# A change to a kernel

A Trainium2 kernel in raw Bass. Each change is traced through the code before it is run; then its result is given, and at the end why.

## The inputs

From the reference program:

~~~python
D_MODEL = 1024
BATCH = 1
SEQ = 1024
DEPTH = 2
CTX_LEN = 256
GRID_W = 64
NORM_EPS = 1e-6
N_MOD = 6
MIX_WIDTH = D_MODEL
SC_WIDTH = MIX_WIDTH // 2
SC_CONV = 3
SC_PAD_LEFT = 1
GLA_HEADS = 4
GLA_VALUE = MIX_WIDTH // 2
GLA_DV = GLA_VALUE // GLA_HEADS
GLA_DK = GLA_DV // 2
GLA_KEY = GLA_HEADS * GLA_DK
GLA_RANK = 16
GLA_TAU = 16.0
GLA_CHUNK = 64
EVEN_SIZES = (SC_WIDTH, SC_WIDTH, SC_WIDTH, GLA_KEY, GLA_VALUE)
EVEN_KV_SIZES = (GLA_KEY, GLA_VALUE, GLA_RANK, GLA_RANK)
EVEN_KV_START = 3 * SC_WIDTH + GLA_KEY + GLA_VALUE
EVEN_IN = EVEN_KV_START + GLA_KEY + GLA_VALUE + 2 * GLA_RANK
EVEN_OUT = SC_WIDTH + GLA_VALUE
LRU_WIDTH = MIX_WIDTH // 2
LRU_HEADS = 4
LRU_HEAD_DIM = LRU_WIDTH // LRU_HEADS
LRU_CONV = 4
LRU_PAD_LEFT = 2
LRU_C = 8.0
SG_WIDTH = MIX_WIDTH // 2
SG_GROUPS = 4
SG_GROUP_DIM = SG_WIDTH // SG_GROUPS
SG_CHUNK = 128
ODD_SIZES = (LRU_WIDTH, LRU_WIDTH, SG_WIDTH, SG_WIDTH)
ODD_IN = 2 * LRU_WIDTH + 2 * SG_WIDTH
N_EXPERTS = 16
~~~

The reference program's inputs, by name, type and shape:

~~~text
x: float32 [1, 1024, 1024]
c: float32 [1, 1024]
ctx: float32 [1, 256, 1024]
c_ctx: float32 [1024]
ada_w: float32 [2, 1024, 6144]
ada_b: float32 [2, 6144]
norm_mix_g: float32 [2, 1024]
norm_ffn_g: float32 [2, 1024]
norm_final_g: float32 [1024]
ev_w_in: float32 [1, 1024, 3104]
ev_conv_w: float32 [1, 3, 512]
ev_conv_b: float32 [1, 512]
ev_decay_up: float32 [1, 2, 16, 256]
ev_decay_b: float32 [1, 2, 256]
ev_norm_g: float32 [1, 512]
ev_w_out: float32 [1, 1024, 1024]
od_w_in: float32 [1, 1024, 2048]
od_conv_w: float32 [1, 4, 512]
od_conv_b: float32 [1, 512]
od_gate_a_w: float32 [1, 2, 4, 128, 128]
od_gate_a_b: float32 [1, 2, 512]
od_gate_x_w: float32 [1, 2, 4, 128, 128]
od_gate_x_b: float32 [1, 2, 512]
od_lambda: float32 [1, 2, 512]
od_sg_norm_g: float32 [1, 512]
od_sg_w: float32 [1, 4, 128, 128]
od_sg_b: float32 [1, 4, 128]
od_w_out: float32 [1, 1024, 1024]
moe_router: float32 [2, 1024, 16]
moe_w_gate: float32 [2, 16, 1024, 1024]
moe_w_up: float32 [2, 16, 1024, 1024]
moe_w_down: float32 [2, 16, 1024, 1024]
~~~

## The kernel

This version passes the check below. Parts that the changes do not touch are left out, as marked.

~~~python
from contextlib import ExitStack
import concourse.bass as bass
from concourse import mybir
F32 = mybir.dt.float32
F32R = mybir.dt.float32r
U32 = mybir.dt.uint32
ALU = mybir.AluOpType
ACT = mybir.ActivationFunctionType
AXX = mybir.AxisListType.X
P = 128
D = 1024
KC = D // P
# ... lines 13 to 15 left out
T = NT * P
LAT = TL * P
CTX = TC * P
BANK = 512
# ... lines 20 to 28 left out
NE = 16
CAPL = 2 * LAT // NE
CAPC = 2 * CTX // NE
# ... lines 32 to 44 left out
def build(nc, I, out):
    ctx = ExitStack()
    with ctx:
# ... lines 48 to 55 left out
        ident = sb("ident", P)
# ... lines 57 to 62 left out
        bc, bc_r = sb_twice("bc", 4 * D)
# ... lines 64 to 84 left out
        gcolT = sb("gcolT", 48)
# ... lines 86 to 89 left out
        R_C, R_Cr = sb_twice("R_C", KC * T)
# ... lines 91 to 119 left out
        XB = [R_W[:, 8192 + D * i:8192 + D * (i + 1)] for i in range(2)]
# ... lines 121 to 123 left out
        cathi = [R_Mr[:, 12288 + D * i:12288 + D * (i + 1)].rearrange("p (k t) -> p k t", k=KC) for i in range(2)]
        hN = [[region[:, a + D * i:a + D * (i + 1)].rearrange("p (k t) -> p k t", k=KC) for i in range(2)]
# ... lines 126 to 141 left out
        uS = [R_H[:, 8192:9216], R_H[:, 9216:10240], R_C[:, 8192:9216], R_C[:, 9216:10240]]
        affT = R_M[:, 14336:14336 + LAT // 2]
        raw = [R_M[:, UNIT * s:UNIT * (s + 1)] for s in range(7)] + [R_H[:, 0:UNIT]]
        wlo = [R_Hr[:, UNIT * s:UNIT * (s + 1)] for s in range(1, 5)]
        whi = [R_Wr[:, UNIT * s:UNIT * (s + 1)] for s in range(4)]
        xhi = [bc_r[:, D * i:D * (i + 1)].rearrange("p (k t) -> p k t", k=KC) for i in range(2)]
        hidh = R_Mr[:, 14336:15360].rearrange("p (k t) -> p k t", k=KC)
        xT = [R_C[:, 1280 * i:1280 * (i + 1)].rearrange("p (k c) -> p k c", k=KC) for i in range(2)]
# ... lines 150 to 155 stand in the diff
        silx = R_C[:, 6400:6912]
        hidc = R_C[:, 6912:7424]
        outc = R_C[:, 7424:8448]
        tkv = R_C[:, 9472:9600]
        tki = R_C[:, 9600:9728].bitcast(U32)
        tmo = R_C[:, 8448:9472]
        sil, hid, eout = XB[0], XB[1], XN
        FB = [R_M[:, D * t:D * (t + 1)] for t in range(TL)]
        ps = ctx.enter_context(nc.psum_tensor("ps", [P, 8, BANK], F32))
        def wide(s, n):
            return ps[:, 3 * s:3 * s + 3, :].rearrange("p b n -> p (b n)")[:, 0:n]
        xres = nc.dram_tensor("xres", [T, D], F32).ap()
        spill = nc.dram_tensor("spill", [P, KC * T], F32).ap()
        xnd = nc.dram_tensor("xnd", [T, D], F32).ap()
        gate_dram = nc.dram_tensor("gate_dram", [6, D], F32).ap()
# ... lines 171 to 295 left out
        raw_slot_loaded = [sem(f"raw_slot_loaded{i}") for i in range(8)]
        unit_high_done = sem("unit_high_done")
        unit_low_done = sem("unit_low_done")
        expert_unit_used = sem("expert_unit_used")
        context_matrix_done = sem("context_matrix_done")
# ... lines 301 to 314 left out
        context_gate_half_copied = sem("context_gate_half_copied")
        context_gate_summed = sem("context_gate_summed")
        context_silu_done = sem("context_silu_done")
        context_up_half_copied = sem("context_up_half_copied")
        context_up_summed = sem("context_up_summed")
        context_down_half_copied = sem("context_down_half_copied")
        context_down_summed = sem("context_down_summed")
        hidden_transposed = sem("hidden_transposed")
        hidden_low_done = sem("hidden_low_done")
        hidden_high_done = sem("hidden_high_done")
        expert_rows_done = sem("expert_rows_done")
        context_expert_rows_done = sem("context_expert_rows_done")
        rows_scattered = sem("rows_scattered")
        context_rows_scattered = sem("context_rows_scattered")
# ... lines 329 to 388 left out
        for i, (name, _, _) in enumerate(units):
# ... lines 390 to 397 left out
        def ada(pe, i):
# ... lines 399 to 401 left out
            if i < N_FIRST:
                w = ada_slot[i % 7]
                pe.wait_ge(raw_slot_loaded[i % 7], 16 * (i // 7 + 1))
# ... lines 405 to 433 left out
        def norm_transposes(pe, n, bank, last):
            pe.wait_ge(tile_normed, n + 1)
            if last is not None:
                pe.wait_ge(h_written_by_vector, last + 1)
                pe.wait_ge(h_written_by_scalar, last + 1)
# ... lines 439 to 448 left out
        def job(pe, j, u, beside=None):
# ... lines 450 to 454 left out
            for part, (c0, cn) in enumerate(SPLIT):
# ... lines 456 to 462 left out
                if part < 2 and beside is not None:
                    what, at = gap_ada(beside, part)
# ... lines 465 to 487 left out
        def v_tile(pe, x, t, s):
            vh, vl = pair_of(high_at, s), pair_of(raw_at, s)
            o = ps[:, 6 + x % 2, 0:256].rearrange("p (u n) -> p u n", u=2)
            for k in range(KC):
                xh, xl = tokens_of(R_Hr, k, t * P, P), tokens_of(R_Cr, k, t * P, P)
# ... lines 493 to 496 left out
        def pe_start(pe):
# ... lines 498 to 500 left out
            pe.transpose(ps[:, 7, P:P + 96], adab_row[0:96, :], ident[0:96, 0:96]).then_inc(vectors_transposed, 1)
# ... lines 502 to 628 left out
        def pe_wout(pe, l):
# ... lines 630 to 640 left out
            for i in range(nt + 3):
                if i < nt:
# ... lines 643 to 651 left out
                    for k in range(KC):
# ... lines 653 to 657 left out
                        for c in range(2):
                            o, cs = ps[:, 4 + 2 * (i % 2) + c, :], slice(c * BANK, (c + 1) * BANK)
                            xh, xl = cathi[i % 2][:, k, :], catlo[l][:, k, i * P:(i + 1) * P]
# ... lines 661 to 682 left out
                if i >= 3:
# ... lines 684 to 687 left out
                    pe.transpose(ps[0:NE, 3, 0:P], sm[:, 32 * (t % 2):32 * (t % 2) + NE], ident[:, :]).then_inc(affinities_transposed, 1)
# ... lines 689 to 691 left out
            pe.transpose(ps[:, 3, 0:ne], tkf[0:ne, :], ident[0:ne, 0:ne]).then_inc(ranked_transposed, 1)
# ... lines 693 to 702 left out
        def act_blocks(act, n, l, t, bank):
# ... lines 704 to 706 left out
            for k in range(KC // 2, KC):
                sc_, sh_ = columns(l, 1, k, t)
# ... lines 709 to 711 left out
        def dve_blocks(dve, n, l, t, bank):
# ... lines 713 to 715 left out
            for k in range(KC // 2):
                sc_, sh_ = columns(l, 1, k, t)
# ... lines 718 to 721 left out
        def act_normed_out(act, n, t, bank):
            act.wait_ge(normed_transposed, n + 1)
            nc.scalar.copy(tile_of(R_C, 4, t), ps[:, bank + 1, :].rearrange("p (k t) -> p k t", k=4)).then_inc(
                h_written_by_scalar, 1)
        def dve_normed_out(dve, n, t, bank):
            dve.wait_ge(normed_transposed, n + 1)
            nc.vector.tensor_copy(tile_of(R_C, 0, t), ps[:, bank, :].rearrange("p (k t) -> p k t", k=4)).then_inc(
                h_written_by_vector, 1)
        MODULATED = [(c0, cn, k) for c0, cn in SPLIT for k in range(KC)]
        def act_h_high(act, l, n0):
# ... lines 732 to 735 left out
            for c0, cn, k in MODULATED:
                sc_, sh_ = columns(l, 0, k, c0 // P)
                nc.scalar.activation(tokens_of(R_Hr, k, c0, cn), tokens_of(R_C, k, c0, cn), ACT.Identity,
                                     bias=sh_, scale=sc_).then_inc(h_high_done, 1)
        def dve_h_low(dve, own, l):
            done = len(MODULATED) * l
            last = None
            for i, (c0, cn, k) in enumerate(MODULATED):
                sc_, sh_ = columns(l, 0, k, c0 // P)
                x = tokens_of(R_C, k, c0, cn)
                dve.wait_ge(h_high_done, done + i + 1)
                full = own.mark(nc.vector.tensor_scalar(x, x, sc_, sh_, ALU.mult, ALU.add))
                if last is not None:
                    dve_h_rest(dve, *last)
                last = (full, c0, cn, k)
            dve_h_rest(dve, *last)
        def dve_h_rest(dve, full, c0, cn, k):
            dve.wait_ge(vector_own, full)
            nc.vector.tensor_tensor(tokens_of(R_Cr, k, c0, cn), tokens_of(R_C, k, c0, cn), tokens_of(R_Hr, k, c0, cn),
                                    ALU.subtract).then_inc(h_low_done, 1)
        def act_weight_high(act, u):
            act.wait_ge(unit_loaded[slot_of[u]], 16 * n_in_slot[u])
            nc.scalar.copy(whigh[slot_of[u]], wraw[slot_of[u]]).then_inc(weight_high_done, 1)
# ... lines 759 to 778 left out
        def dve_ada_columns(dve, a):
# ... lines 780 to 784 left out
            for w in range(2):
                src = columns_.rearrange("p (j q r) -> p r q j", j=4, q=4)[:, w]
# ... lines 787 to 823 left out
        def dve_decay_in(dve, pd):
            j = job_at[("dec", pd, False)]
            dve.wait_ge(job_done, j + 1)
            nc.vector.tensor_scalar(BX[:, pd, :], wide(j % 2, T), vcol[:, VEC["decay_b"] + pd:VEC["decay_b"] + pd + 1],
                                    None, ALU.add).then_inc(job_emptied_by_vector, 1)
# ... lines 829 to 1020 left out
        def load_gate_rows(sp, l):
            sp.wait_ge(gate_rows_stored, 64 if l == 0 else 96)
            for m, (l_, row, _, _) in enumerate(GATE_ROWS):
                if l_ == l:
                    sp.dma_start(bc[:, row * D:(row + 1) * D], gate_dram[m].partition_broadcast(P)).then_inc(gate_rows_loaded, 16)
# ... lines 1026 to 1029 left out
        def act_weights_high(act, l, c):
# ... lines 1031 to 1039 left out
            nc.scalar.copy(whi_out[:, 2 * c:2 * c + 2, :], wout[:, 2 * c:2 * c + 2, :]).then_inc(wout_high_done, 1)
# ... lines 1041 to 1066 left out
        def dve_wout(dve, own, l):
# ... lines 1068 to 1075 left out
            for i in range(nt + 3):
                if i + 1 < nt:
                    dve_tile_low(dve, l, i + 1)
                if i < nt:
# ... lines 1080 to 1085 left out
                    nc.vector.tensor_tensor(XB[n % 2], XB[n % 2], y, ALU.add).then_inc(residual_added, 1)
# ... lines 1087 to 1119 left out
            first, diff, v2, i2 = sm[:, 0:NE], sm[:, NE:2 * NE], sm[:, 2 * NE:3 * NE], sm[:, 3 * NE:4 * NE]
# ... lines 1121 to 1131 left out
        def act_wout(act, own, l):
# ... lines 1133 to 1140 left out
            for i in range(nt + 3):
# ... lines 1142 to 1145 left out
                if 2 <= i <= nt + 1:
# ... lines 1147 to 1149 left out
                    nc.scalar.copy(logit_parts[:, :], ps[:, 2, 0:P]).then_inc(logit_parts_copied, 1)
# ... lines 1151 to 1164 left out
        def sp_wout(sp, l):
# ... lines 1166 to 1185 left out
            sl, sc_ = (x_rows, c_rows) if l == 0 else (xres, xres)
            if l == 1:
                sp.wait_ge(spatial_gate_applied, TL + 4)
            for i in range(nt + 1):
                if i < nt:
# ... lines 1191 to 1196 left out
                    sp.dma_start(XB[n % 2], tok_tile(sl, sc_, i)).then_inc(tile_loaded[n % 2], 16)
# ... lines 1198 to 1221 left out
        def first_unit(l, m, e, odd):
            if isinstance(e, int) and e == 0 and m < 2:
                return 12 * NE * l + 4 * m, 4 * m
            if isinstance(e, int) and e == NE - 1 and m == 2:
                return 12 * NE * (l + 1) - 4, 4
            return 12 * NE * l + 12 * e + (-4, 0, 16)[m], (0 if odd else 4, 4 if odd else 0, 4 if odd else 0)[m]
        def loads_before(l, m, e2, odd):
            if isinstance(e2, int) and e2 == 0 and not odd and m < 2:
                return 24 * l
            if isinstance(e2, int) and e2 == NE // 2 - 1 and odd and m == 2:
                return 24 * l + 23
            return 24 * l + 3 * e2 + (((-1, 0, 2), (1, 1, 3))[odd][m])
        def matrix_order(e2, odd, l):
            e = 2 * e2 + odd
            steps = [] if isinstance(e, int) and e == NE else [(0, e, e2, odd), (1, e, e2, odd)]
            if not (isinstance(e, int) and e == 0):
                steps.append((2, e - 1, e2 if odd else e2 - 1, 1 - odd))
            return steps
        def moe_steps(eng, step):
            step(0, 0)
            step(0, 1)
            with eng.Fori(1, NE // 2 - 1) as e2:
                step(e2, 0)
                step(e2, 1)
            step(NE // 2 - 1, 0)
            step(NE // 2 - 1, 1)
        def units_done(l, m, e):
            return first_unit(l, m, e, 0)[0] + 4
        def matrix_number(m, e):
            if isinstance(e, int) and e == 0 and m < 2:
                return m
# ... lines 1253 to 1258 stand in the diff
        def sp_moe(sp, l):
            n0 = NE * l
            w = [I[x].rearrange("l e (j k p) n -> (l e j) p k n", j=4, p=P)
                 for x in ("moe_w_gate", "moe_w_up", "moe_w_down")]
            def load(m, e, e2, odd):
                u, slot = first_unit(l, m, e, odd)
                for j in range(4):
                    if isinstance(u, int) and u + j < 12 * NE * l + 6:
                        continue
# ... lines 1268 to 1278 stand in the diff
            if l == 1:
                sp.dma_start(bc[:, 3 * D:4 * D], I["norm_final_g"].partition_broadcast(P)).then_inc(odd_weights_loaded, 16)
            def step(e2, odd):
                for m in matrix_order(e2, odd, l):
                    load(*m)
            moe_steps(sp, step)
            load(2, NE - 1, NE // 2 - 1, 1)
        def pe_moe(pe, l):
            n0 = NE * l
            C = CAPC if l == 0 else 0
            def unit(m, e, e2, odd, j, lo, hi, bank):
                u, slot = first_unit(l, m, e, odd)
                pe.wait_ge(unit_high_done, u + j + 1)
                pe.wait_ge(unit_low_done, u + j + 1)
                wh, wl = (x[j].rearrange("p (k n) -> p k n", k=2) for x in (whi, wlo))
                for kk in range(2):
                    k = 2 * j + kk
                    for c in range(2):
                        o, cs = ps[:, bank + c, :], slice(c * BANK, (c + 1) * BANK)
                        pe.matmul(o, hi[:, k, :], wh[:, kk, cs], start=(k == 0), stop=False)
# ... lines 1299 to 1315 stand in the diff
                                       ident[:, :])
                if C:
# ... lines 1318 to 1347 stand in the diff
                        if not first:
# ... lines 1349 to 1372 stand in the diff
                                       ident[:, :])
                if C:
# ... lines 1375 to 1390 stand in the diff
            def high(m, e, e2, odd, j):
                u, slot = first_unit(l, m, e, odd)
                first_ada = (2, 1, 1, 1, 1, 1, 1, 0)[slot + j]
                act.wait_ge(raw_slot_loaded[slot + j], 16 * (loads_before(l, m, e2, odd) + 1 + first_ada))
                if not (isinstance(u, int) and u + j < 4):
                    act.wait_ge(expert_unit_used, u + j - 3)
                nc.scalar.copy(whi[j], raw[slot + j]).then_inc(unit_high_done, 1)
            def token_columns(n, par):
                x = xT[par]
                act.wait_ge(rows_transposed, n + 1)
                for k in range(KC // 2, KC):
                    sc_, sh_ = columns(l, 1, k, 0)
                    ins = nc.scalar.activation(x[:, k, 0:P], ps[:, 5, (k % 4) * P:(k % 4 + 1) * P], ACT.Identity,
                                               bias=sh_, scale=sc_)
                ins.then_inc(tokens_by_scalar, 1)
            def token_high(n, par):
# ... lines 1407 to 1419 stand in the diff
                n = n0 + e
                known = isinstance(e2, int)
                first, last = known and e == 0, known and e == NE - 1
                order_ = matrix_order(e2, odd, l)
# ... lines 1424 to 1429 stand in the diff
                if not last:
                    token_columns(n + 1, 1 - odd)
                high(*up, 2)
                act.wait_ge(expert_unit_used, units_done(l, 0, e))
                if not first:
                    act.wait_ge(hidden_done, n)
                nc.scalar.activation(sil, ps[:, 0:2, :].rearrange("p b n -> p (b n)"), ACT.Silu).then_inc(silu_done, 1)
                high(*up, 3)
                if C:
# ... lines 1439 to 1445 stand in the diff
                    act.wait_ge(context_gate_summed, n + 1)
                    nc.scalar.activation(silx[0:2 * C, :], silx[0:2 * C, :], ACT.Silu).then_inc(context_silu_done, 1)
                if not first:
                    for j in range(3):
# ... lines 1450 to 1464 stand in the diff
                act.wait_ge(tile_stored[0], 16 * (NT // 2))
            else:
                act.wait_ge(tile_stored[0], 16 * (NT // 2 + TL // 2))
            act.wait_ge(logits_done, NT if l == 0 else NT + TL)
            for j in range(3):
                high(0, 0, 0, 0, j)
            token_columns(n0, 0)
            token_high(n0, 0)
# ... lines 1473 to 1479 stand in the diff
            def low(m, e, e2, odd, j):
# ... lines 1481 to 1487 stand in the diff
                    sc_, sh_ = columns(l, 1, k, 0)
                    ins = nc.vector.tensor_scalar(x[:, k, 0:P], ps[:, 4, (k % 4) * P:(k % 4 + 1) * P], sc_, sh_,
# ... lines 1490 to 1496 stand in the diff
                dve.wait_ge(tokens_high_done, n + 1)
                x = xT[par][:, :, 0:P]
                nc.vector.tensor_tensor(xlo[par][:, :, 0:P], x, xhi[par], ALU.subtract).then_inc(tokens_low_done, 1)
            def result(e):
                n = n0 + e
                first = isinstance(e, int) and e == 0
                dve.wait_ge(expert_unit_used, units_done(l, 2, e))
                if not first:
                    dve.wait_ge(rows_scattered, n * 16)
# ... lines 1506 to 1523 stand in the diff
                known = isinstance(e2, int)
                first, last = known and e == 0, known and e == NE - 1
# ... lines 1526 to 1541 stand in the diff
                    for j in range(3):
                        low(*down, j)
                dve.wait_ge(expert_unit_used, units_done(l, 1, e))
                dve.wait_ge(silu_done, n + 1)
                if not first:
                    dve.wait_ge(hidden_transposed, n)
# ... lines 1548 to 1554 stand in the diff
                if not first:
                    low(*down, 3)
                for j in range(2 if last else 3):
# ... lines 1558 to 1571 stand in the diff
                dve.wait_ge(tile_stored[1], 16 * (NT // 2))
                dve.wait_ge(normed_stored, 16 * NT)
            else:
                dve.wait_ge(tile_stored[1], 16 * (NT // 2 + TL // 2))
# ... lines 1576 to 1587 stand in the diff
                at = spill[:, T * b:T * (b + 1)] if kind == "bg" else spill[:, T * (4 + b):T * (5 + b)]
                if kind == "bg":
                    pool.wait_ge(job_emptied_by_vector, emptied["dve"][j + 1])
                elif kind == "g":
                    pool.wait_ge(job_emptied_by_scalar, emptied["act"][j + 1])
                else:
                    continue
                pool.dma_start(at, TMP[2 + b % 2]).then_inc(spilled[b % 2], 16)
# ... lines 1596 to 1598 left out
            pool.dma_start(R_C[:, 4 * T:6 * T], spill[:, 4 * T:6 * T]).then_inc(features_reloaded, 16)
            pool.wait_ge(ada_unit_used, KC * (LATE[0] + 1))
            pool.wait_ge(features_reloaded, 16)
            pool.dma_start(R_C[:, 6 * T:8 * T], spill[:, 6 * T:8 * T]).then_inc(features_reloaded, 16)
            pool.wait_ge(features_reloaded, 32)
            pool.dma_start(R_C[:, 0:4 * T], spill[:, 0:4 * T]).then_inc(features_reloaded, 16)
        def pool_moe(pool, l):
            n0 = NE * l
            C = CAPC if l == 0 else 0
            def gather(count, first):
                n, e = count - 1, count - 1 - n0
                if not first:
                    pool.wait_ge(rows_gathered, n * 16)
                    pool.wait_ge(rows_transposed, n)
                pool.tensor_copy(gidx[:, 0:1], icolT[:, bass.ds(e, 1)]).then_inc(gather_index_set, 1)
                if C:
                    if not first:
                        pool.wait_ge(context_rows_gathered, n * 16)
                    pool.tensor_copy(gidx[0:C, 1:2], icolT[0:C, bass.ds(e + 32, 1)]).then_inc(context_gather_index_set, 1)
                pool.wait_ge(tokens_chosen, l + 1)
                pool.wait_ge(gather_index_set, count)
                pool.indirect_dma_start(out=xg, out_offset=None, in_=xnd,
                                        in_offset=bass.IndirectOffsetOnAxis(ap=gidx[:, 0:1], axis=0)).then_inc(rows_gathered, 16)
                if C:
                    pool.wait_ge(tokens_chosen, l + 1)
                    pool.wait_ge(context_gather_index_set, count)
                    pool.indirect_dma_start(out=xgc[0:C, :], out_offset=None, in_=xnd,
                                            in_offset=bass.IndirectOffsetOnAxis(ap=gidx[0:C, 1:2], axis=0)).then_inc(context_rows_gathered, 16)
            def scatter(count, first):
                n, e = count - 1, count - 1 - n0
                pool.wait_ge(expert_rows_done, count)
                if not first:
                    pool.wait_ge(rows_scattered, n * 16)
                    if C:
                        pool.wait_ge(context_rows_scattered, n * 16)
                pool.tensor_copy(gidx[:, 2:3], icolT[:, bass.ds(e, 1)]).then_inc(scatter_index_set, 1)
                if C:
                    pool.tensor_copy(gidx[0:C, 3:4], icolT[0:C, bass.ds(e + 32, 1)]).then_inc(context_scatter_index_set, 1)
                pool.wait_ge(tokens_chosen, l + 1)
                pool.wait_ge(scatter_index_set, count)
                pool.indirect_dma_start(out=xres, out_offset=bass.IndirectOffsetOnAxis(ap=gidx[:, 2:3], axis=0),
                                        in_=eout, in_offset=None, compute_op=ALU.add).then_inc(rows_scattered, 16)
                if C:
                    pool.wait_ge(tokens_chosen, l + 1)
                    pool.wait_ge(context_scatter_index_set, count)
                    pool.wait_ge(context_expert_rows_done, count)
                    pool.indirect_dma_start(out=xres, out_offset=bass.IndirectOffsetOnAxis(ap=gidx[0:C, 3:4], axis=0),
                                            in_=outc[0:C, :], in_offset=None, compute_op=ALU.add).then_inc(context_rows_scattered, 16)
# ... lines 1647 to 1661 left out
        def sp_final(sp):
            sp.wait_ge(rows_scattered, 16 * 2 * NE)
            sp.wait_ge(expert_rows_done, 2 * NE)
# ... lines 1665 to 1672 left out
        def act_final(act):
            n0 = norm0["final"]
            act.wait_ge(rows_scattered, 16 * 2 * NE)
            for t in range(TL):
# ... lines 1677 to 1680 left out
                nc.scalar.activation(st[:, q + 1:q + 2], st[:, q:q + 1], ACT.Sqrt, bias=epsc[:, 0:1],
                                     scale=1.0 / D).then_inc(root_taken, 1)
# ... lines 1683 to 1741 left out
        def act_odd(act, own):
# ... lines 1743 to 1755 left out
            nc.scalar.copy(sgwT.rearrange("p g n -> p (g n)"), ps[:, 7, :]).then_inc(spatial_weights_copied, 1)
# ... lines 1757 to 1759 left out
            for kind, b in odd_order:
# ... lines 1761 to 1777 left out
                if kind == "xb":
                    nc.scalar.copy(TMP[b], w).then_inc(job_emptied_by_scalar, 1)
# ... lines 1780 to 1805 left out
        def dve_odd(dve, own):
# ... lines 1807 to 1816 left out
            for kind, b in odd_order:
# ... lines 1818 to 1871 left out
                elif kind == "gx":
# ... lines 1873 to 1883 left out
                    if d == 0:
                        own.do(nc.vector.tensor_tensor_scan(h[:, LAT:T], TMP[0][:, LAT:T], TMP[1][:, LAT:T], 0.0,
                                                            ALU.mult, ALU.add))
                        nc.vector.tensor_tensor_scan(HL[:, c, :], TMP[0][:, 0:LAT], TMP[1][:, 0:LAT], h[:, T - 1:T],
                                                     ALU.mult, ALU.add).then_inc(lru_item_done, 1)
                    else:
# ... lines 1890 to 1895 left out
                        nc.vector.tensor_tensor(HL[:, c, :], HL[:, c, :], h[:, 0:LAT], ALU.add).then_inc(lru_item_done, 1)
# ... lines 1897 to 1909 left out
        def _(pool):
# ... lines 1911 to 1938 left out
        def _(sp):
# ... lines 1940 to 1949 left out
            for name, src, rows in small:
                sp.dma_start(vrow[VEC[name]:VEC[name] + rows, :],
                             flat(src).rearrange("(r n) -> r n", n=P)).then_inc(small_vectors_loaded, 16)
            sp.dma_start(adab_row[0:96, :], flat(I["ada_b"]).rearrange("(r n) -> r n", n=P)).then_inc(small_vectors_loaded, 16)
            for i in range(N_FIRST):
                if i >= 7:
                    sp.wait_ge(ada_unit_used, i - 6)
                sp.dma_start(ada_slot[i % 7], ada_source(i)).then_inc(raw_slot_loaded[i % 7], 16)
# ... lines 1958 to 1966 left out
            for i in range(len(even_late)):
                if index["cg0"] + i + 2 < n_even:
                    load_unit(index["cg0"] + i + 2)
                for part in range(2):
                    what, at = gap_ada(i, part)
# ... lines 1972 to 1986 left out
            sp.wait_ge(expert_unit_used, 12 * NE)
# ... lines 1988 to 1990 left out
            sp.wait_ge(context_rows_scattered, 16 * NE)
# ... lines 1992 to 2003 left out
        def _(pe):
# ... lines 2005 to 2013 left out
        def _(act):
# ... lines 2015 to 2061 left out
        def _(dve):
# ... lines 2063 to 2147 left out
~~~

## The check

Each version is built for the chip and then run in the instruction-level simulator with its race detector on. The run must end, and the outputs must be finite and agree with the reference within bounds. A version can fail by a data race, a semaphore race, a deadlock, NaN or inf, wrong values, a read of memory that it has not written, or a refusal by the build. The simulator fills memory that was never written with NaN and refuses most reads of bytes that still belong to an earlier tile. The race detector takes semaphore waits and drains, with what follows from them, as order. Queue order serves between TensorE's matmuls and transposes, except in the row-tile case below; on another engine it does not order a compute instruction's write after an earlier compute instruction's read, whatever the distance. It also counts as data races, when nothing orders them, two engines on one PSUM bank and 32-partition quadrant, reads included; two matmuls from different row tiles of one tiling mode into one bank and quadrant; and two Pool instructions in which different Q7 cores both read or both write the same 16 partitions, the cores being counted from each operand's start partition. A wait on an engine's compute instruction covers its earlier compute instructions. Most reads of SBUF or PSUM bytes last written under another tensor's name are refused, padding included.

## Change 1, to the kernel above

~~~diff
--- before.py
+++ after.py
@@ -150,6 +150,8 @@
         hidT = R_C[:, 2560:3840].rearrange("p (k c) -> p k c", k=KC)
         xlo = [R_Cr[:, 1280 * i:1280 * (i + 1)].rearrange("p (k c) -> p k c", k=KC) for i in range(2)]
         hidlo = R_Cr[:, 2560:3840].rearrange("p (k c) -> p k c", k=KC)
+        xctx = [x[:, :, P:P + CAPC] for x in xT]
+        hctx = [R_C[:, 9728 + KC * CAPC * i:9728 + KC * CAPC * (i + 1)].rearrange("p (k c) -> p k c", k=KC) for i in range(2)]
         xg = R_C[:, 3840:4864]
         xgc = R_C[:, 4864:5888]
         tmc = R_C[:, 5888:6400]
@@ -1253,6 +1255,11 @@
             if isinstance(e, int) and e == NE - 1 and m == 2:
                 return 3 * NE - 1
             return 3 * e + (-1, 0, 4)[m]
+        def slot_loads(l, m, e, e2, odd, j):
+            at = first_unit(l, m, e, odd)[1] + j
+            return raw_slot_loaded[at], 16 * (loads_before(l, m, e2, odd) + 1 + (2, 1, 1, 1, 1, 1, 1, 0)[at])
+        def context_banks(e, odd):
+            return (7, 6, 7, 7, 6) if odd or isinstance(e, int) and e == 0 else (6, 7, 6, 6, 7)
         def load_first_unit(sp, l, u):
             w = (I["moe_w_gate"], I["moe_w_up"])[u // 4].rearrange("l e (j k p) n -> (l e j) p k n", j=4, p=P)
             sp.dma_start(raw[u].rearrange("p (k n) -> p k n", k=2), w[4 * NE * l + u % 4]).then_inc(raw_slot_loaded[u], 16)
@@ -1268,11 +1275,12 @@
                     if isinstance(u, int) and u + j == 12 * NE * l + 6:
                         sp.wait_ge(logits_done, NT if l == 0 else NT + TL)
                     if not (isinstance(u, int) and u < 12 * NE * l + 8):
-                        if l == 0:
-                            if j == 0:
-                                sp.wait_ge(context_matrix_done, matrix_number(m, e) - 1)
-                        else:
+                        if l == 1:
                             sp.wait_ge(unit_low_done, u + j - 7)
+                        elif odd == (m != 0):
+                            sp.wait_ge(expert_unit_used, u + j - 7)
+                        elif j == 0:
+                            sp.wait_ge(context_matrix_done, matrix_number(m, e) - 1)
                     src = w[m][(n0 + e) * 4 + j] if isinstance(e, int) else \
                         w[m][bass.ds((n0 + e) * 4 + j, 1)].rearrange("a p k n -> p (a k) n")
                     sp.dma_start(raw[slot + j].rearrange("p (k n) -> p k n", k=2), src).then_inc(raw_slot_loaded[slot + j], 16)
@@ -1299,17 +1307,19 @@
                         pe.matmul(o, hi[:, k, :], wl[:, kk, cs], start=False, stop=False)
                         ins = pe.matmul(o, lo[:, k, 0:P], wh[:, kk, cs], start=False, stop=(k == KC - 1))
                 ins.then_inc(expert_unit_used, 1)
-            def context_matrix(m, e, odd, full, cbank):
+            def context_matrix(m, e, e2, odd, full, cbank, ahead=False):
                 slot = first_unit(l, m, e, odd)[1]
                 for j in range(4):
+                    if ahead:
+                        pe.wait_ge(*slot_loads(l, m, e, e2, odd, j))
                     w = raw[slot + j].rearrange("p (k n) -> p k n", k=2)
                     for kk in range(2):
                         for c in range(2):
                             q = 2 * kk + c
-                            ins = pe.matmul(ps[32 * q:32 * q + C, cbank, :], full[:, 2 * j + kk, P:P + C],
+                            ins = pe.matmul(ps[32 * q:32 * q + C, cbank, :], full[:, 2 * j + kk, :],
                                             w[:, kk, c * BANK:(c + 1) * BANK], start=(j == 0), stop=(j == 3))
                 ins.then_inc(context_matrix_done, 1)
-            def token_columns(n):
+            def token_columns(n, bank):
                 pe.wait_ge(rows_gathered, (n + 1) * 16)
                 for k in range(KC):
                     ins = pe.transpose(ps[:, 4 + k // 4, (k % 4) * P:(k % 4 + 1) * P], xg[:, k * P:(k + 1) * P],
@@ -1318,30 +1328,23 @@
                     pe.wait_ge(constants_made, 1)
                     pe.wait_ge(context_rows_gathered, (n + 1) * 16)
                     for k in range(KC):
-                        ins = pe.transpose(ps[:, 7, k * C:(k + 1) * C], xgc[0:C, k * P:(k + 1) * P], ident[0:C, 0:C])
+                        ins = pe.transpose(ps[:, bank, k * C:(k + 1) * C], xgc[0:C, k * P:(k + 1) * P], ident[0:C, 0:C])
                 ins.then_inc(rows_transposed, 1)
-            def down(e, e2, odd, gate_read):
+            def down(e, e2, odd):
                 pe.wait_ge(hidden_low_done, n0 + e + 1)
                 for j in range(4):
                     unit(2, e, e2, odd, j, hidlo, hidh, 4)
-                if C:
-                    gate_read()
-                    context_matrix(2, e, odd, hidT, 6)
             def step(e2, odd):
                 e = 2 * e2 + odd
                 n = n0 + e
                 known = isinstance(e2, int)
                 first, second, last = known and e == 0, known and e == 1, known and e == NE - 1
-                x, xl, xh = xT[odd], xlo[odd], xhi[odd]
+                xl, xh = xlo[odd], xhi[odd]
+                token_bank, gate_bank, up_bank, hidden_bank, down_bank = context_banks(e, odd)
+                before = matrix_order(e2, odd, l)[2][1:] if not first else None
                 pe.wait_ge(tokens_low_done, n + 1)
                 if not first:
                     pe.wait_ge(silu_done, n)
-                def down_read():
-                    if not first and not second:
-                        pe.wait_ge(context_down_half_copied, n - 1)
-                        pe.wait_ge(context_down_summed, n - 1)
-                def gate_read():
-                    pe.wait_ge(context_gate_summed, n + 1)
                 for j in range(4):
                     unit(0, e, e2, odd, j, xl, xh, 0)
                     if j == 2 and not last:
@@ -1349,24 +1352,33 @@
                             pe.wait_ge(hidden_low_done, n)
                             if not second:
                                 pe.wait_ge(expert_rows_done, n - 1)
-                        token_columns(n + 1)
-                if C:
-                    down_read()
-                    context_matrix(0, e, odd, x, 6)
+                                if C:
+                                    pe.wait_ge(context_down_half_copied, n - 1)
+                                    pe.wait_ge(context_down_summed, n - 1)
+                        token_columns(n + 1, token_bank)
+                if not first:
+                    pe.wait_ge(hidden_low_done, n)
+                if C and (odd or first):
+                    context_matrix(0, e, e2, odd, xctx[odd], gate_bank)
                 if not last:
                     pe.wait_ge(tokens_by_vector, n + 2)
-                if not first:
-                    pe.wait_ge(hidden_low_done, n)
-                    if not second:
-                        pe.wait_ge(expert_rows_done, n - 1)
+                if not first and not second:
+                    pe.wait_ge(expert_rows_done, n - 1)
+                    if C and last:
+                        pe.wait_ge(context_down_half_copied, n - 1)
+                        pe.wait_ge(context_down_summed, n - 1)
+                if C and (odd or first):
+                    context_matrix(1, e, e2, odd, xctx[odd], up_bank, ahead=True)
                 for j in range(4):
                     unit(1, e, e2, odd, j, xl, xh, 2)
-                if C:
-                    context_matrix(1, e, odd, x, 7)
+                if C and not (odd or first):
+                    context_matrix(1, e, e2, odd, xctx[odd], up_bank)
+                    pe.wait_ge(context_gate_summed, n + 1)
+                    context_matrix(2, *before, hctx[1 - odd], down_bank, ahead=True)
                 if not first:
                     if not last:
                         pe.wait_ge(tokens_by_scalar, n + 2)
-                    down(*matrix_order(e2, odd, l)[2][1:], gate_read)
+                    down(*before)
                 pe.wait_ge(hidden_done, n + 1)
                 for k in range(KC):
                     ins = pe.transpose(ps[:, 2 + k // 4, (k % 4) * P:(k % 4 + 1) * P], hid[:, k * P:(k + 1) * P],
@@ -1375,16 +1387,23 @@
                     pe.wait_ge(constants_made, 1)
                     pe.wait_ge(context_hidden_done, n + 1)
                     for k in range(4):
-                        ins = pe.transpose(ps[:, 7, k * 2 * C:(k + 1) * 2 * C], hidc[0:2 * C, k * P:(k + 1) * P],
+                        ins = pe.transpose(ps[:, hidden_bank, k * 2 * C:(k + 1) * 2 * C], hidc[0:2 * C, k * P:(k + 1) * P],
                                            ident[0:2 * C, 0:2 * C])
                 ins.then_inc(hidden_transposed, 1)
-            token_columns(n0)
+                if C and odd:
+                    pe.wait_ge(context_gate_summed, n + 1)
+                    context_matrix(2, *before, hctx[1 - odd], down_bank)
+                    if not last:
+                        pe.wait_ge(hidden_low_done, n + 1)
+                        context_matrix(*matrix_order(e2 + 1, 0, l)[0], xctx[0], context_banks(e + 1, 0)[1], ahead=True)
+            token_columns(n0, 7)
             moe_steps(pe, step)
+            pe.wait_ge(expert_rows_done, n0 + NE - 1)
+            down(NE - 1, NE // 2 - 1, 1)
             if C:
                 pe.wait_ge(context_down_half_copied, n0 + NE - 1)
                 pe.wait_ge(context_down_summed, n0 + NE - 1)
-            pe.wait_ge(expert_rows_done, n0 + NE - 1)
-            down(NE - 1, NE // 2 - 1, 1, lambda: None)
+                context_matrix(2, NE - 1, NE // 2 - 1, 1, hctx[1], 6)
         def act_moe(act, l):
             n0 = NE * l
             C = CAPC if l == 0 else 0
@@ -1407,13 +1426,13 @@
                 act.wait_ge(tokens_by_scalar, n + 1)
                 act.wait_ge(tokens_by_vector, n + 1)
                 nc.scalar.copy(xhi[par], xT[par][:, :, 0:P]).then_inc(tokens_high_done, 1)
-            def context_down(e):
+            def context_down(e, bank):
                 n = n0 + e
                 act.wait_ge(context_matrix_done, matrix_number(2, e) + 1)
                 if not (isinstance(n, int) and n == 0):
                     act.wait_ge(context_expert_rows_done, n)
                 for c in range(2):
-                    ins = nc.scalar.copy(tmo[0:C, c * BANK:(c + 1) * BANK], ps[64 + 32 * c:64 + 32 * c + C, 6, :])
+                    ins = nc.scalar.copy(tmo[0:C, c * BANK:(c + 1) * BANK], ps[64 + 32 * c:64 + 32 * c + C, bank, :])
                 ins.then_inc(context_down_half_copied, 1)
             def step(e2, odd):
                 e = 2 * e2 + odd
@@ -1424,6 +1443,7 @@
                 up, down = order_[1], order_[2] if not first else None
                 nxt = matrix_order(*((e2, 1) if odd == 0 else (e2 + 1, 0)), l)
                 following = nxt[0]
+                _, gate_bank, up_bank, _, down_bank = context_banks(e, odd)
                 high(*order_[0], 3)
                 high(*up, 0)
                 high(*up, 1)
@@ -1439,7 +1459,7 @@
                     act.wait_ge(context_matrix_done, matrix_number(0, e) + 1)
                     if not first:
                         act.wait_ge(context_hidden_done, n)
-                    nc.scalar.copy(tmc[0:2 * C, :], ps[64:128, 6, :]).then_inc(context_gate_half_copied, 1)
+                    nc.scalar.copy(tmc[0:2 * C, :], ps[64:128, gate_bank, :]).then_inc(context_gate_half_copied, 1)
                 if not last:
                     token_high(n + 1, 1 - odd)
                 if C:
@@ -1450,15 +1470,17 @@
                         high(*down, j)
                 if C:
                     act.wait_ge(context_matrix_done, matrix_number(1, e) + 1)
-                    nc.scalar.copy(tmc[0:2 * C, :], ps[64:128, 7, :]).then_inc(context_up_half_copied, 1)
+                    nc.scalar.copy(tmc[0:2 * C, :], ps[64:128, up_bank, :]).then_inc(context_up_half_copied, 1)
                 if not first:
                     high(*down, 3)
                 for j in range(2 if last else 3):
                     high(*following, j)
-                if C and not first:
-                    context_down(e - 1)
+                if C and not first and not odd:
+                    context_down(e - 1, down_bank)
                 act.wait_ge(hidden_transposed, n + 1)
                 nc.scalar.copy(hidh, ps[:, 2:4, :].rearrange("p b (k t) -> p (b k) t", k=4)).then_inc(hidden_high_done, 1)
+                if C and odd:
+                    context_down(e - 1, down_bank)
                 if last:
                     high(*following, 2)
             if l == 0:
@@ -1473,7 +1495,7 @@
             moe_steps(act, step)
             high(2, NE - 1, NE // 2 - 1, 1, 3)
             if C:
-                context_down(NE - 1)
+                context_down(NE - 1, 6)
         def dve_moe(dve, l):
             n0 = NE * l
             C = CAPC if l == 0 else 0
@@ -1481,7 +1503,7 @@
                 u, slot = first_unit(l, m, e, odd)
                 dve.wait_ge(unit_high_done, u + j + 1)
                 nc.vector.tensor_tensor(wlo[j], raw[slot + j], whi[j], ALU.subtract).then_inc(unit_low_done, 1)
-            def token_columns(n, par):
+            def token_columns(n, par, bank):
                 x = xT[par]
                 dve.wait_ge(rows_transposed, n + 1)
                 for k in range(KC // 2):
@@ -1490,7 +1512,7 @@
                                                   ALU.mult, ALU.add)
                 for k in range(KC if C else 0):
                     sc_, sh_ = columns(l, 1, k, TL)
-                    ins = nc.vector.tensor_scalar(x[:, k, P:P + C], ps[:, 7, k * C:(k + 1) * C], sc_, sh_,
+                    ins = nc.vector.tensor_scalar(x[:, k, P:P + C], ps[:, bank, k * C:(k + 1) * C], sc_, sh_,
                                                   ALU.mult, ALU.add)
                 ins.then_inc(tokens_by_vector, 1)
             def token_low(n, par):
@@ -1506,18 +1528,20 @@
                 nc.vector.scalar_tensor_tensor(out=eout, in0=ps[:, 4:6, :].rearrange("p b n -> p (b n)"),
                                                scalar=gcolT[:, bass.ds(e, 1)], in1=bc[:, 2 * D:3 * D],
                                                op0=ALU.mult, op1=ALU.mult).then_inc(expert_rows_done, 1)
-                if C:
-                    dve.wait_ge(context_down_half_copied, n + 1)
-                    for c in range(2):
-                        o = tmo[0:C, c * BANK:(c + 1) * BANK]
-                        ins = nc.vector.tensor_tensor(o, o, ps[32 * c:32 * c + C, 6, :], ALU.add)
-                    ins.then_inc(context_down_summed, 1)
-                    dve.wait_ge(context_down_summed, n + 1)
-                    if not first:
-                        dve.wait_ge(context_rows_scattered, n * 16)
-                    nc.vector.scalar_tensor_tensor(out=outc[0:C, :], in0=tmo[0:C, :],
-                                                   scalar=gcolT[0:C, bass.ds(e + 32, 1)], in1=bc[0:C, 3 * D:4 * D],
-                                                   op0=ALU.mult, op1=ALU.mult).then_inc(context_expert_rows_done, 1)
+            def context_result(e, bank):
+                n = n0 + e
+                first = isinstance(e, int) and e == 0
+                dve.wait_ge(context_down_half_copied, n + 1)
+                for c in range(2):
+                    o = tmo[0:C, c * BANK:(c + 1) * BANK]
+                    ins = nc.vector.tensor_tensor(o, o, ps[32 * c:32 * c + C, bank, :], ALU.add)
+                ins.then_inc(context_down_summed, 1)
+                dve.wait_ge(context_down_summed, n + 1)
+                if not first:
+                    dve.wait_ge(context_rows_scattered, n * 16)
+                nc.vector.scalar_tensor_tensor(out=outc[0:C, :], in0=tmo[0:C, :],
+                                               scalar=gcolT[0:C, bass.ds(e + 32, 1)], in1=bc[0:C, 3 * D:4 * D],
+                                               op0=ALU.mult, op1=ALU.mult).then_inc(context_expert_rows_done, 1)
             def step(e2, odd):
                 e = 2 * e2 + odd
                 n = n0 + e
@@ -1526,16 +1550,17 @@
                 order_ = matrix_order(e2, odd, l)
                 up, down = order_[1], order_[2] if not first else None
                 following = matrix_order(*((e2, 1) if odd == 0 else (e2 + 1, 0)), l)[0]
+                token_bank, gate_bank, up_bank, hidden_bank, down_bank = context_banks(e, odd)
                 low(*order_[0], 3)
                 low(*up, 0)
                 low(*up, 1)
                 if not last:
-                    token_columns(n + 1, 1 - odd)
+                    token_columns(n + 1, 1 - odd, token_bank)
                 low(*up, 2)
                 low(*up, 3)
                 if C:
                     dve.wait_ge(context_gate_half_copied, n + 1)
-                    nc.vector.tensor_tensor(silx[0:2 * C, :], tmc[0:2 * C, :], ps[0:2 * C, 6, :], ALU.add).then_inc(context_gate_summed, 1)
+                    nc.vector.tensor_tensor(silx[0:2 * C, :], tmc[0:2 * C, :], ps[0:2 * C, gate_bank, :], ALU.add).then_inc(context_gate_summed, 1)
                 if not last:
                     token_low(n + 1, 1 - odd)
                 if not first:
@@ -1548,7 +1573,7 @@
                 nc.vector.tensor_tensor(hid, sil, ps[:, 2:4, :].rearrange("p b n -> p (b n)"), ALU.mult).then_inc(hidden_done, 1)
                 if C:
                     dve.wait_ge(context_up_half_copied, n + 1)
-                    nc.vector.tensor_tensor(tmc[0:2 * C, :], tmc[0:2 * C, :], ps[0:2 * C, 7, :], ALU.add).then_inc(context_up_summed, 1)
+                    nc.vector.tensor_tensor(tmc[0:2 * C, :], tmc[0:2 * C, :], ps[0:2 * C, up_bank, :], ALU.add).then_inc(context_up_summed, 1)
                     dve.wait_ge(context_up_summed, n + 1)
                     dve.wait_ge(context_silu_done, n + 1)
                     nc.vector.tensor_tensor(hidc[0:2 * C, :], tmc[0:2 * C, :], silx[0:2 * C, :], ALU.mult).then_inc(context_hidden_done, 1)
@@ -1558,14 +1583,18 @@
                     low(*following, j)
                 if not first:
                     result(e - 1)
+                    if C and not odd:
+                        context_result(e - 1, down_bank)
                 dve.wait_ge(hidden_high_done, n + 1)
                 ins = nc.vector.tensor_tensor(hidlo[:, :, 0:P],
                                               ps[:, 2:4, :].rearrange("p b (k t) -> p (b k) t", k=4), hidh, ALU.subtract)
                 if C:
-                    src = ps[:, 7, 0:8 * C].rearrange("p (k h t) -> p h k t", k=4, h=2)
+                    src = ps[:, hidden_bank, 0:8 * C].rearrange("p (k h t) -> p h k t", k=4, h=2)
                     for h in range(2):
-                        ins = nc.vector.tensor_copy(hidT[:, 4 * h:4 * h + 4, P:P + C], src[:, h])
+                        ins = nc.vector.tensor_copy(hctx[odd][:, 4 * h:4 * h + 4, :], src[:, h])
                 ins.then_inc(hidden_low_done, 1)
+                if C and odd:
+                    context_result(e - 1, down_bank)
                 if last:
                     low(*following, 2)
             if l == 0:
@@ -1576,12 +1605,14 @@
                 dve.wait_ge(normed_stored, 16 * (NT + TL))
             low(0, 0, 0, 0, 0)
             low(0, 0, 0, 0, 1)
-            token_columns(n0, 0)
+            token_columns(n0, 0, 7)
             token_low(n0, 0)
             low(0, 0, 0, 0, 2)
             moe_steps(dve, step)
             low(2, NE - 1, NE // 2 - 1, 1, 3)
             result(NE - 1)
+            if C:
+                context_result(NE - 1, 6)
         def pool_spills(pool):
             for kind, b, _ in even_late:
                 j = job_at.get((kind, b, False))
~~~

### Trace

1. Hunks in order.
 - Views: adds `xctx` (slice of `xT`) and `hctx[i]`, R_C columns 9728 + 256*i.
 - Helpers: `slot_loads` (semaphore and count per raw slot) and `context_banks` (banks 6 and 7 by parity).
 - `sp_moe`: layer-0 reload waits split between `expert_unit_used` and `context_matrix_done`.
 - `pe_moe`: context matmuls reordered, some ahead of their units with `ahead=True`; banks become variables; the final down moves.
 - `act_moe`: banks as arguments; `context_down` moves after the `hidh` copy on odd steps.
 - `dve_moe`: `context_result` split from `result`; hidden context goes to `hctx[odd]`, not `hidT`.

2. Space and names. `xT` is 1280 wide, 8 x 160, so CAPC is 32 and each `hctx` is 256 columns: 9728-9984 and 9984-10240. R_C holds KC*T = 8*1280 = 10240. The neighbour `tki` ends at 9728. Does a read meet another name? `hctx` is written and read under R_C. `xlo` overwrites only `[:, :, 0:P]` under R_Cr, so `xctx` columns keep the R_C name. Uses of R_C in left-out lines cannot be checked; the first `hctx` write stands behind `hidden_high_done`, long after `logits_done`.

3. Is `context_matrix_done` still numbered right? New PE order: g0, u0 (step 0); g1, u1, d0, g2 (step 1); u2, d1 (step 2); g3, u3, d2, g4 (step 3); at the end g15, u15, d14, d15. `matrix_number` gives 0, 1; 2, 3, 4, 5; 6, 7; 8, 9, 10, 11; 44, 45, 46, 47. The order agrees. Unit order g, u, d is unchanged, so `expert_unit_used` agrees: matrix M has units 4M to 4M+3, slot 4*(M%2).

4. Reload waits. Matrix M overwrites M-2, which three engines read: ACT (high), DVE (low), PE (context).
 - g1 (M=2) over g0: odd=1, m=0, so context count >= 1; g0's context follows its units.
 - u1 (3) over u0: `expert_unit_used` >= 5+j; u0's context was issued ahead of its units.
 - d0 (4) over g1: count >= 3; g1's context follows its units.
 - g2 (5) over u1: unit wait, 13+j; u1 ahead.
 - u2 (6) over d0: count >= 5; d0 after its units.
 - d1 (7) over g2: unit wait, 21+j; g2's context ran at the end of step 1, ahead.
 - g3 (8) over u2: count >= 7; after. u3 (9) over d1: units 29+j; ahead.
 - d14 (46) over g15: count >= 45. d15 (47) over u15: units 181+j; ahead.
Each unit wait covers the low and high reads, since `unit` waits on `unit_low_done`, and covers the earlier context matmuls of the same engine. The parity test fits every case.

5. Ahead counts. u0: slots 4-7, `loads_before` 0. u1: 1. g2 as (0, 2, 1, 0): 3-1 = 2, slot sequence u0, u1, g2. d1 as (2, 1, 0, 1): 3, after g2. u3: 4. g14 from loop e2=6: 3*7-1 = 20, and (41-1)/2 = 20. The 16*(n+1+ada) form equals the one in `high`. The next load into a slot waits on this use, so no other increment can satisfy the wait.

6. PSUM banks 6 and 7.
 - Step 0: tokens of 1 in 7, g0 in 6, u0 in 7 after `tokens_by_vector` >= 2, hidden in 7 after `context_hidden_done`.
 - Step 1: tokens of 2 in 7 after `hidden_low_done` >= 1. g1 in 6: g0 was read before `context_hidden_done` 1. u1 in 7 after `tokens_by_vector` >= 3; hidden in 7. d0 in 6 after `context_gate_summed` >= 2. g2 in 7 after `hidden_low_done` >= 2.
 - Step 2: tokens of 3 in 6 after `context_down_summed` >= 1. u2 in 6 after `tokens_by_vector` >= 4. d1 in 7 after `context_gate_summed` >= 3. Hidden in 6 after `context_hidden_done` 3.
 - Step 3: tokens of 4 in 7 after down counts >= 2, that is d1; g3 in 6 after `hidden_low_done` >= 3.
 - Step 15 makes no tokens, so u15 in 7 must wait for d13: the `C and last` branch waits for 14. d15 in 6 waits for 15, that is d14.
ACT reads quadrants 2-3 before DVE reads 0-1, and the DVE sum waits for the half copy, so both engines are covered. The Trainium skill's PSUM page says `first_mm` clears per bank and quadrant; each quadrant q gets exactly one start at j=0, so groups do not clear each other.

7. Buffer reuse. `hctx[0]` is rewritten in step 2 behind `hidden_high_done` 3, hence behind `hidden_transposed` 3, which PE issues after d0's context in step 1. `hctx[1]` in step 3 likewise follows d1 in step 2. `xT[0]` context columns are rewritten in step 3 after `rows_transposed`, which follows g2 and u2. g2 reads `xctx[0]` at the end of step 1, with `tokens_by_vector` >= 3 already waited. `down` reaches d15 after `hidden_low_done` 16, so `hctx[1]` is filled.

8. Deadlock, odd step 1. PE's u1 needs its loads, gated by u0 units: done. After the hidden transposes d0 needs the gate sum, which is earlier. g2 needs `hidden_low_done` 2: ACT's three `high(*following, j)` need g2 loaded (gated by u1 units; in front of them in SP's queue are d0's loads, gated by g1's context) and d0 units used, all before the transposes. ACT's `context_down` comes after `hidden_high_done`, DVE's `context_result` after `hidden_low_done`. No cycle.

9. Deadlock, even step 2. d1's context waits for d1 loads, behind u2's loads (gated by d0's context, step 1) and g2's units. The gate sum 3 needs ACT's copy, which needs g2's context, already issued, and `silu` after g2's units. ACT's `high` of g3 needs u2's context (count 7) and d1's units; both come earlier in PE than `hidden_transposed`. `context_down(1)` needs count 8 and `context_expert_rows_done` 1, from step 1. DVE's `context_result(1)` needs the scatter of expert 0, whose inputs are finished in step 1. Nothing circular.

10. Last step and pool. In step 15 ACT runs `high` of d15 0-1, `hidh`, `context_down(14)`, then unit 2; d15's load needs only u15's units. Pool's `scatter` waits on `context_expert_rows_done`; on odd steps that arrives at step end, independent of the next tokens. The pool loop is left out, but every step's context rows finish without the following step's gather. With C=0 in layer 1 the new branches vanish and `unit_low_done` gating remains.

11. Other operands. Matmul shapes remain [128, 32] by [128, 512] at quadrant starts; GpSimd sees no PSUM. `tmo` is rewritten only after `context_expert_rows_done`. After layer 0 the last context matmul still follows the last units, so SP's tail waits see the same order.

12. Weighing: no open fault. The riskiest new access is the raw-slot reload after a context matmul run ahead; `elif odd == (m != 0): sp.wait_ge(expert_unit_used, u + j - 7)` closes it, and bank 7 for u15 is closed by the `C and last` waits. The remaining doubt lies in left-out lines. The forecast is a pass.

Verdict before the run: it passes the check (chance of passing: 87 in 100).

### Result

The version passed the check. It also gave the right result on a Trainium2 chip.

## Why change 1 passed

A near version failed with a data race:

~~~text
RaceCondition: Single-core race (core 0)
WRITE(R_C) without proper synchronization with prior op READ(R_C) which is PE instruction #3864, but this WRITE is only synchronized with PE instructions through #3862.
Prior Instruction I-5666 :  PE Matmult out=[dt.float32@ps_set+134144:[[4096, 32], [1, 512]]] in=[dt.float32@R_M_set+512:[[15360, 128], [1, 512]], dt.float32@R_C_set+2688:[[10240, 128], [1, 32]]] start_tensor_calc=True stop_tensor_calc=False tile_size=(128, 32) tile_position=(0, 32) 
Current Instruction I-13592 : DVE TensorCopy out=[dt.float32@R_C_set+2688:[[10240, 128], [160, 4], [1, 32]]] in=[dt.float32@ps_set+3584:[[4096, 128], [64, 4], [1, 32]]] 
~~~

From that version to this one (the hunks that bear on the fault; 2 others are left out):

~~~diff
--- before.py
+++ after.py
@@ -151,4 +151,6 @@
         xlo = [R_Cr[:, 1280 * i:1280 * (i + 1)].rearrange("p (k c) -> p k c", k=KC) for i in range(2)]
         hidlo = R_Cr[:, 2560:3840].rearrange("p (k c) -> p k c", k=KC)
+        xctx = [x[:, :, P:P + CAPC] for x in xT]
+        hctx = [R_C[:, 9728 + KC * CAPC * i:9728 + KC * CAPC * (i + 1)].rearrange("p (k c) -> p k c", k=KC) for i in range(2)]
         xg = R_C[:, 3840:4864]
         xgc = R_C[:, 4864:5888]
@@ -1315,5 +1317,5 @@
                         for c in range(2):
                             q = 2 * kk + c
-                            ins = pe.matmul(ps[32 * q:32 * q + C, cbank, :], full[:, 2 * j + kk, P:P + C],
+                            ins = pe.matmul(ps[32 * q:32 * q + C, cbank, :], full[:, 2 * j + kk, :],
                                             w[:, kk, c * BANK:(c + 1) * BANK], start=(j == 0), stop=(j == 3))
                 ins.then_inc(context_matrix_done, 1)
@@ -1367,11 +1369,11 @@
                         pe.wait_ge(context_down_summed, n - 1)
                 if C and (odd or first):
-                    context_matrix(1, e, e2, odd, x, up_bank, ahead=True)
+                    context_matrix(1, e, e2, odd, xctx[odd], up_bank, ahead=True)
                 for j in range(4):
                     unit(1, e, e2, odd, j, xl, xh, 2)
                 if C and not (odd or first):
-                    context_matrix(1, e, e2, odd, x, up_bank)
+                    context_matrix(1, e, e2, odd, xctx[odd], up_bank)
                     pe.wait_ge(context_gate_summed, n + 1)
-                    context_matrix(2, *before, hidT, down_bank, ahead=True)
+                    context_matrix(2, *before, hctx[1 - odd], down_bank, ahead=True)
                 if not first:
                     if not last:
@@ -1391,8 +1393,8 @@
                 if C and odd:
                     pe.wait_ge(context_gate_summed, n + 1)
-                    context_matrix(2, *before, hidT, down_bank)
+                    context_matrix(2, *before, hctx[1 - odd], down_bank)
                     if not last:
                         pe.wait_ge(hidden_low_done, n + 1)
-                        context_matrix(*matrix_order(e2 + 1, 0, l)[0], xT[0], context_banks(e + 1, 0)[1], ahead=True)
+                        context_matrix(*matrix_order(e2 + 1, 0, l)[0], xctx[0], context_banks(e + 1, 0)[1], ahead=True)
             token_columns(n0, 7)
             moe_steps(pe, step)
@@ -1402,5 +1404,5 @@
                 pe.wait_ge(context_down_half_copied, n0 + NE - 1)
                 pe.wait_ge(context_down_summed, n0 + NE - 1)
-                context_matrix(2, NE - 1, NE // 2 - 1, 1, hidT, 6)
+                context_matrix(2, NE - 1, NE // 2 - 1, 1, hctx[1], 6)
         def act_moe(act, l):
             n0 = NE * l
@@ -1590,5 +1592,5 @@
                     src = ps[:, hidden_bank, 0:8 * C].rearrange("p (k h t) -> p h k t", k=4, h=2)
                     for h in range(2):
-                        ins = nc.vector.tensor_copy(hidT[:, 4 * h:4 * h + 4, P:P + C], src[:, h])
+                        ins = nc.vector.tensor_copy(hctx[odd][:, 4 * h:4 * h + 4, :], src[:, h])
                 ins.then_inc(hidden_low_done, 1)
                 if C and odd:
~~~

The riskiest place is the odd step. There `context_matrix(2, *before, hctx[1 - odd], down_bank)` stands after the `then_inc(hidden_transposed, 1)`, so the chain `hidden_transposed`, `hidh` copy, `hidden_high_done` lets DVE copy the new hidden context without waiting for that matmul. Two buffers keep this right. In step 1 PE reads `hctx[0]` while DVE writes `hctx[odd]`, which is `hctx[1]`. The next write of `hctx[0]` is in step 2 behind `hidden_transposed` 3, which PE issues after the step 1 matmul.

The near version used `hidT` columns P to P+C for both. Its message names R_C+2688, which is 2560+128, and R_M+512, which is raw slot 0 with c=1. Slot 0 holds an even expert's down matrix, read in an odd step. DVE's source, ps+3584, is bank 7, the odd step's `hidden_bank`. DVE was ordered only through PE #3862, and the read is #3864. That #3862 is the last hidden transpose is likely.

In the kernel before the change one `hidT` sufficed, because `down` ran its context matmul before the hidden transposes. The rule, that a wait on an engine's compute instruction covers its earlier compute instructions and not its later ones, comes from the stated check and shows in the message.

The trace in hindsight. The forecast was right. Step 7 decided it: "`hctx[0]` is rewritten in step 2 behind `hidden_high_done` 3, hence behind `hidden_transposed` 3, which PE issues after d0's context in step 1". That is the ordering the near version's run shows missing with one buffer. Step 12 ranked the raw-slot reload riskiest instead; step 4 had closed that too.

The matrix numbers, unit waits, load counts and bank orders recount as written. Step 2 rested partly on left-out uses of R_C, and step 10 on the left-out Pool loop; the pass settles both for the simulator, and the correct chip result agrees.

To carry over. When a matmul is moved behind the increment that another engine uses as leave to overwrite its operand, check that the overwriting write waits for that matmul or that the operand has a second buffer, and with a second buffer that the first buffer's next write waits on that matmul or on a compute instruction issued after it.
